# A change to a kernel

A Trainium2 kernel in raw Bass. Each change is traced through the code before it is run; then its result is given, and at the end why.

## The inputs

From the reference program:

~~~python
D_MODEL = 1024
BATCH = 1
SEQ = 512
DEPTH = 2
POOL_WIDTH = D_MODEL // 4
FOURIER_WIDTH = D_MODEL // 4
ATTN_WIDTH = D_MODEL // 2
POOL_WINDOWS = (2, 4, 8, 16)
N_POOL_GROUPS = len(POOL_WINDOWS)
POOL_GROUP_DIM = POOL_WIDTH // N_POOL_GROUPS
N_FOURIER_GROUPS = 4
FOURIER_GROUP_DIM = FOURIER_WIDTH // N_FOURIER_GROUPS
ATTN_HEADS = 4
ATTN_HEAD_DIM = ATTN_WIDTH // (2 * ATTN_HEADS)
ATTN_V_DIM = 2 * ATTN_HEAD_DIM
Q_BLOCK = 128
D_FF = 2816
IN_COLS = POOL_WIDTH + FOURIER_WIDTH + 3 * ATTN_WIDTH
NORM_EPS = 1e-6
HEAD_DIM = 64
N_HEADS_MOBA = 6
N_HEADS_DIL = 6
N_HEADS_MEM = 4
D_MOBA = N_HEADS_MOBA * HEAD_DIM
D_DIL = N_HEADS_DIL * HEAD_DIM
D_MEM = N_HEADS_MEM * HEAD_DIM
D_MIX = D_MOBA + D_DIL + D_MEM
D_IN = 4 * D_MOBA + 4 * D_DIL + 2 * D_MEM
N_MEM = 256
MOBA_BLOCK = 256
MOBA_TOPK = 3
MOBA_Q_CHUNK = 32
DIL_PATTERNS = ((128, 1), (512, 4), (2048, 16))
ROPE_THETA = 10000.0
EPS = 1e-6
_drawn_inputs = setup_inputs
def setup_inputs(seed=0):
    out = dict(first_inputs(seed))
    for name, value in second_inputs(seed + 1).items():
        if name != "x":
            out[name + "_2"] = value
    return out
def setup_inputs(seed=0):
    import zlib
    import numpy as np
    out = dict(_drawn_inputs(seed))
    spreads = {}
    factors = {'mem_2': 2.718, 'norm_g_2': 8.0, 'mem_norm_g_2': 8.0, 'qk_g_2': 8.0}
    for name, (base, spread) in spreads.items():
        noise = np.random.default_rng([zlib.crc32(name.encode()), seed]).standard_normal(out[name].shape)
        drawn = base * np.exp(spread * noise) if base else spread * noise
        out[name] = __import__('jax').numpy.asarray(drawn.astype(out[name].dtype))
    for name, factor in factors.items():
        out[name] = (out[name] * factor).astype(out[name].dtype)
    return out
~~~

## The kernel

This version passes the check below. Parts that the changes do not touch are left out, as marked.

~~~python
from contextlib import ExitStack
import math
import numpy as np
import concourse.bass as bass
from concourse import mybir
F32 = mybir.dt.float32
F32R = mybir.dt.float32r
ALU = mybir.AluOpType
ACT = mybir.ActivationFunctionType
AX_X = mybir.AxisListType.X
P = 128
D = 1024
T = 512
KB = D // P
TB = T // P
LAYERS = 2
# ... lines 17 to 26 left out
OUT_PANELS = 4
LAYER1_PANELS = 2 * FFN_PANELS + MIX_PANELS + OUT_PANELS
GROUPS = 8
LAYER2_PANELS = 2 * GROUPS + OUT_PANELS
BASE2 = LAYERS * LAYER1_PANELS
# ... lines 32 to 43 left out
G_NORM, G_MEM, G_QK, NV2 = 0, 8, 16, 32
# ... lines 45 to 58 left out
NORMED = ("a", "f", "q", "k", "v")
# ... lines 60 to 63 left out
STEPS = 8
MEM_UNITS = 2 * TB
GROUP_PAIRS = GROUPS - 2
UNITS2 = MEM_UNITS + GROUP_PAIRS * TB
class Stage:
    def __init__(self, l, gi, branch):
        self.l, self.gi, self.branch = l, gi, branch
        self.memory = branch is None
        self.last = gi == GROUPS - 1
        if self.memory:
            self.every, self.widths = 1, [256] * MEM_UNITS
            self.u0, self.outs0 = UNITS2 * l, GROUPS * l
        else:
            self.every, self.widths = 2, [P * (b + 1) for b in range(TB)]
            self.u0 = UNITS2 * l + MEM_UNITS + TB * (gi - 2)
            self.outs0 = GROUPS * l + gi
# ... lines 80 to 84 left out
def lagged(here, before, s, lag):
    i = s - lag
    stage = here if i >= 0 else before
    i %= STEPS
    if stage is None or s - lag >= STEPS or i % stage.every:
        return None
    return stage, i // stage.every
def ends_group(u):
    return u % TB == TB - 1
def run_stages(l, step, producer, last=None, tail=None):
# ... lines 95 to 101 stand in the diff
    for s in range(LAG_Y):
        step(None, before, s, tail)
def shape_constants():
    i = np.arange(P)
    consts = np.zeros((P, NC), np.float64)
    consts[:, C_ID * P:(C_ID + 1) * P] = np.eye(P)
# ... lines 108 to 111 left out
    lag = i[:, None] + (T - P) - np.arange(TOE)[None]
    dist = np.abs(lag)
    causal = np.where(lag >= 0, 0.0, MASKED)
    count = ((lag <= 128).astype(int) + (lag % 4 == 0) + (lag % 16 == 0)) * (lag >= 0)
    dilated = np.where(count > 0, np.log(np.maximum(count, 1)), MASKED)
    t = np.arange(T)
    recip = np.zeros((P, 2, T))
    for g, w in enumerate(WINDOWS):
        cnt = np.minimum(t + w - 1 - w // 2 + 1, T) - np.maximum(t - w // 2, 0)
        recip[64 * (g % 2):64 * (g % 2) + 64, g // 2] = 1.0 / cnt
    inv = (10000.0 ** (-np.arange(32, dtype=np.float32) / np.float32(32))).astype(np.float32)
    ang = (t.astype(np.float32)[:, None] * inv[None]).astype(np.float32).astype(np.float64)
    sign = np.where(i % 64 < 32, -1.0, 1.0)[:, None]
    rope = np.stack([np.cos(ang).T[i % 32], sign * np.sin(ang).T[i % 32]], 1)
    c64 = 2 * np.pi * np.outer(np.arange(64), np.arange(64)) / 64
    chan = np.zeros((P, 2, P))
    for g in range(2):
        s = slice(64 * g, 64 * g + 64)
        chan[s, 0, s] = np.cos(c64) / 8
        chan[s, 1, s] = np.sin(c64) / 8
    cs = 2 * np.pi * (np.outer(t, t) % T) / T
    seq = np.stack([np.cos(cs), -np.sin(cs)]) / math.sqrt(T)
# ... lines 134 to 141 left out
def build(nc, x, mem, stream, vecs1, vecs2, final_g, lamv, consts, dist, masks, recip, rope, out):
    ctx = ExitStack()
    with ctx:
# ... lines 145 to 149 left out
        h_hi = sb("h_hi", [P, KB, T], F32R)
        h_lo = sb("h_lo", [P, KB, T], F32R)
# ... lines 152 to 156 left out
        v2_all = sb("v2_all", [P, LAYERS * NV2])
# ... lines 158 to 162 left out
        scale2 = sb("scale2", [P, T])
        eps2 = sb("eps2", [P, T])
        sq = sb("sq", [P, 2, T])
# ... lines 166 to 168 left out
        hraw = sb("hraw", [P, 2, T])
# ... lines 170 to 215 left out
        rope_sb = sb("rope_sb", [P, 2, T], F32, two)
# ... lines 217 to 222 left out
        xs = sb("xs", [P, 2, T], F32, two)
# ... lines 224 to 237 left out
        ps = ctx.enter_context(nc.psum_tensor("ps", [P, 8, 512], F32))
# ... lines 239 to 244 left out
        lo_split = sem("lo_split")
        panel_done = sem("panel_done")
# ... lines 247 to 259 left out
        gate_raw = sem("gate_raw")
# ... lines 261 to 290 left out
        chunk_ready = sem("chunk_ready")
        hn_in = sem("hn_in")
        hn_mm = sem("hn_mm")
        hn_ms = sem("hn_ms")
        hn_rot = sem("hn_rot")
        xs_ready = sem("xs_ready")
        turned = sem("turned")
        hn_guess = sem("hn_guess")
        hn_out = sem("hn_out")
        v_in = sem("v_in")
# ... lines 301 to 303 left out
        g_in = sem("g_in")
# ... lines 305 to 313 left out
        def _(sp):
# ... lines 315 to 322 left out
            def turn(l, gi, j):
                rot = 12 * l + 2 * (gi - 2) + j
                sp.wait_ge(xs_ready, rot + 1)
                if rot:
                    sp.wait_ge(hn_rot, rot)
                for i in range(4):
                    o, n = 32 * i, 32 * (i ^ 1)
                    sp.dma_start(hraw[o:o + 32, 1, :], xs[n:n + 32, j, :]).then_inc(turned, 16)
# ... lines 331 to 352 left out
        def _(pe):
            def three(dst, l_hi, l_lo, r_hi, r_lo, first, last):
                pe.matmul(dst, l_hi, r_hi, start=first, stop=False)
                pe.matmul(dst, l_hi, r_lo, start=False, stop=False)
                return pe.matmul(dst, l_lo, r_hi, start=False, stop=last)
            def panel(p):
                pe.wait_ge(lo_split, p + 1)
            def first_panel(n, p, s):
# ... lines 361 to 368 left out
                mm.then_inc(panel_done, 1)
                pe.wait_ge(square_sum, n + 1)
                pe.matmul(ps[:, SUM_BANK, :], const(C_MEAN), sq[:, 0, :], start=True, stop=True).then_inc(mean_ready, 1)
            def up(p, c, s):
# ... lines 373 to 378 left out
                mm.then_inc(panel_done, 1)
            def down(p, d, s, F, first=False, last=False):
# ... lines 381 to 391 left out
                mm.then_inc(panel_done, 1)
# ... lines 393 to 411 left out
            def project_out(p0, odd, ready, order=range(KB), begun=(0, 0, 0, 0)):
                for j in range(OUT_PANELS):
# ... lines 414 to 421 left out
                    mm.then_inc(panel_done, 1)
# ... lines 423 to 426 left out
            def mixer1(l, n, p0):
                lo0 = NU * l
                def finish(i, mm):
                    mm.then_inc(unit_ready if MIX_UNITS[i][3] is None else panel_done, 1)
# ... lines 431 to 464 left out
                for e in range(2):
# ... lines 466 to 474 left out
                    if e == 0:
                        mm.then_inc(panel_done, 1)
                i += 2
                for j in range(2):
# ... lines 479 to 490 left out
                    if j == 0:
                        mm.then_inc(panel_done, 1)
# ... lines 493 to 551 left out
            def chunk_slices(s):
                return [t[:, s, :].rearrange("p (k g n) -> p k g n", k=KB, g=2) for t in (w_hi, w_lo)]
            def mem_chunk(c, p, act_hi, act_lo, width):
# ... lines 555 to 560 left out
                mm.then_inc(panel_done if c % 2 else chunk_ready, 1)
            def head_mean(G, j, width):
                pe.wait_ge(hn_in, 2 * G + j + 1)
# ... lines 564 to 591 left out
            def attention_step(here, before, s, produce):
                unit = lagged(here, before, s, 0)
                if unit:
                    stage, u = unit
                    if s == 0 and not here.memory:
                        pe.wait_ge(hn_out, GROUPS * here.l + here.gi + 1)
                    if u and stage.memory:
                        pe.wait_ge(t_exp, stage.u0 + u)
                    elif not stage.memory:
                        pe.wait_ge(t_exp if u == 0 and before.memory else t_max, stage.u0 + u)
                    scores(stage, u).then_inc(t_scores, 1)
                unit = lagged(here, before, s, LAG_OUT)
                if unit and ends_group(unit[1]):
                    stage, u = unit
                    pe.wait_ge(t_tlo, stage.u0 + u + 1)
                    if not stage.memory:
                        pe.wait_ge(v_tlo, 7 * stage.l + stage.gi)
                    elif u >= TB:
                        pe.wait_ge(t_y, stage.outs0 + 1)
                    outputs(stage, u).then_inc(t_o, 1)
                unit = lagged(here, before, s, LAG_TR)
                if unit:
                    stage, u = unit
                    pe.wait_ge(t_att, stage.u0 + u + 1)
                    if not stage.memory:
                        pe.wait_ge(t_tlo, stage.u0 + u)
                    elif u >= 2:
                        pe.wait_ge(t_tlo, stage.u0 + u - 1)
                    for h in range(2):
                        for kb in range(stage.widths[u] // P):
                            if stage.memory:
                                n = 256 * h + P * kb
                                dst, src = ps[:, 2 + u % 2, n:n + P], att2[:, h, 256 * (u % 2) + P * kb:256 * (u % 2) + P * kb + P]
                            else:
# ... lines 626 to 667 stand in the diff
            def stack2(l):
                n = 3 * LAYERS + l
                p0 = BASE2 + LAYER2_PANELS * l
                g0 = GROUPS * l
                pe.wait_ge(memh_ready, 8 * (l + 1))
                for c in range(4):
# ... lines 674 to 678 left out
                mem_chunk(0, p0 + 2, h_hi, h_lo, T)
# ... lines 680 to 684 left out
                mem_chunk(1, p0 + 2, h_hi, h_lo, T)
                pe.wait_ge(hn_ms, 2 * g0 + 2)
                head_mean(g0 + 1, 0, T)
                pe.wait_ge(v_in, 7 * l + 1)
                mem_chunk(2, p0 + 2, h_hi, h_lo, T)
                head_mean(g0 + 1, 1, T)
                pe.wait_ge(scale_in, l + 1)
                for c in range(2):
                    for tb in range(2):
                        mm = pe.transpose(ps[:, 4, 256 * tb + P * c:256 * tb + P * c + P],
# ... lines 695 to 700 stand in the diff
                    if s > 3:
                        return
                    g = s // 2
                    if s == 0:
                        panel(p0 + 2 * GROUPS)
                        pe.wait_ge(t_max, UNITS2 * (l + 1))
# ... lines 707 to 709 left out
                def beside_last(s):
                    if s == 2:
                        panel(p0 + 2 * GROUPS + 1)
# ... lines 713 to 716 left out
                run_stages(l, attention_step, producer, beside_last, tail)
                project_out(p0 + 2 * GROUPS, 0, lambda i: pe.wait_ge(y_ready, 8 * l + i + 1), Y_ORDER,
                            (KB - 1, STEPS - 2, 0, 0))
            pe.wait_ge(in_small, 16 * 5)
            pe.wait_ge(lam_in, 1)
            pe.matmul(ps[:, 7, 0:4], newt[0:64, 0, 0:P], hraw[0:64, 0, 0:4],
# ... lines 723 to 732 left out
        def _(act):
            def split(p, s):
                act.wait_ge(raw_ready[s], 8 * (p - s) + 16)
                for half in range(2):
                    c = slice(PANEL // 2 * half, PANEL // 2 * (half + 1))
                    act.activation(w_hi[:, s, c], raw[:, s, c], ACT.Copy).then_inc(hi_split, 1)
            def split_after(p, s):
                act.wait_ge(panel_done, p + 1)
                split(p + 2, s)
            def guesses(src, width, done):
# ... lines 743 to 746 left out
                act.activation(newt[:, 0, w], guess[:, 0, w], ACT.Square).then_inc(done, 1)
            def pair_guesses(width):
# ... lines 749 to 751 left out
                act.activation(newt[:, :, w], guess[:, :, w], ACT.Square).then_inc(hn_guess, 1)
            def gain1(l, at):
                return v1_all[:, NV1 * l + at:NV1 * l + at + KB]
            def gained(n, gain, last_panel=None, odd=0, h_used=False):
                def square(i):
                    slot = (sq[:, 0, :], sq[:, 1, :], hraw[:, 0, :], hraw[:, 1, :],
                            ps[:, 4, :], ps[:, 6, :], ps[:, 7, :], ps[:, 5, :])[i]
                    act.activation(slot, x_sb[:, DONE_ORDER[i], :], ACT.Square).then_inc(square_ready, 1)
                def high(i):
                    m = DONE_ORDER[i]
                    act.activation(h_hi[:, m, :], x_sb[:, m, :], ACT.Copy,
                                   scale=gain[:, m:m + 1]).then_inc(h_hi_ready, 1)
                if h_used:
# ... lines 765 to 767 left out
                    act.wait_ge(panel_done, last_panel + 1)
# ... lines 769 to 779 left out
            def gained2(n, gain, last_panel, h_used):
                def square(i):
                    act.activation(y[:, i, :], x_sb[:, DONE_ORDER[i], :], ACT.Square).then_inc(square_ready, 1)
                def high(i):
                    m = DONE_ORDER[i]
                    act.activation(h_hi[:, m, :], x_sb[:, m, :], ACT.Copy,
                                   scale=gain[:, m:m + 1]).then_inc(h_hi_ready, 1)
# ... lines 787 to 797 left out
            def feed_forward(F, p0, odd, before_two=False):
                def two_silu(i):
                    for e in range(2):
                        split_after(p0 + 2 * i + e, (odd + e) % 2)
                        act.wait_ge(gate_in, FB * F + 2 * i + e + 1)
                        act.activation(hraw[:, e, :], hraw[:, e, :], ACT.Silu).then_inc(silu_ready, 1)
                if F == 0:
                    two_silu(0)
                    act.wait_ge(in_two, 16)
                    act.activation(mem_sqs[:], mem_sb[:], ACT.Square).then_inc(mem_sq, 1)
# ... lines 808 to 813 left out
                    act.activation(newt[:, 1, 0:256], guess[:, 1, 0:256], ACT.Square).then_inc(mem_guess, 1)
# ... lines 815 to 817 left out
                for d in range(DOWN_PANELS - 1):
                    split_after(pd + d, (odd + d) % 2)
                    if before_two and d == 7:
                        load_memory()
                        act.dma_start(mask[:].rearrange("p a n -> p (a n)"), masks).then_inc(in_two, 16)
                        act.dma_start(rope_sb[:].rearrange("p a n -> p (a n)"), rope).then_inc(in_two, 16)
            def mixer1(l, p0):
                act.dma_start(dist_sb[:], dist).then_inc(in_mix, 16)
                act.dma_start(rec_sb[:].rearrange("p a n -> p (a n)"), recip).then_inc(in_mix, 16)
                for i, (kind, c, bank, ends) in enumerate(MIX_UNITS):
# ... lines 828 to 837 left out
                    else:
                        act.wait_ge(panel_done, p0 + ends + 1)
                    src, scale = hraw[:, i % 2, :] if kind in NORMED else ps[:, bank, :], 1.0
# ... lines 841 to 854 left out
                    else:
                        dst, scale = h_hi[:, c, :], gain1(l, G_POOL)[:, c:c + 1]
                    act.activation(dst, src, ACT.Copy, scale=scale).then_inc(unit_hi, 1)
                    if (kind, c) == ("pool", 1):
                        split_after(p0 + ends, (ends + 1) % 2)
                def head_bias(h):
                    if h >= 2:
                        act.wait_ge(s_max, UNITS1 * l + TB * (h - 1))
                    act.activation(bias[:, h % 2, :], dist_sb[:], ACT.Copy, scale=-SLOPES[h]).then_inc(bias_ready, 1)
# ... lines 864 to 867 left out
                for s in range(UNITS1 + 7):
                    if s >= 6 and (s - 6) % TB == TB - 1 and s - 6 < UNITS1:
                        h = (s - 6) // TB
                        act.wait_ge(s_o, 2 * (HEADS1 * l + h + 1))
                        act.activation(sq[:, 0, :], ps[:, 6 + h % 2, :], ACT.Square).then_inc(s_osq, 1)
# ... lines 873 to 884 left out
                    if 3 <= s <= UNITS1 + 2:
# ... lines 886 to 890 left out
                        act.activation(at_hi[:, :, P * b:P * b + P],
                                       ps[:, 4 + u % 2, :].rearrange("p (k n) -> p k n", k=TB),
                                       ACT.Copy).then_inc(s_thi, 1)
                for j in range(OUT_PANELS - 1):
                    split_after(p0 + MIX_PANELS + j, (j + 1) % 2)
            def head_norm_in(j, bank, width, gain):
                w = slice(0, width)
                g = v2_all[:, bass.ds(gain, 1)]
                act.activation(xs[:, j, w], ps[:, bank, w], ACT.Copy, scale=g)
                act.activation(sq[:, j, w], ps[:, bank, w], ACT.Square).then_inc(hn_in, 1)
            def mean_square(i, j, bank, width):
# ... lines 902 to 918 stand in the diff
                unit = lagged(here, before, s, LAG_TR)
                if unit:
                    stage, u = unit
                    b, kbs = u % TB, stage.widths[u] // P
                    act.wait_ge(t_tr, stage.u0 + u + 1)
                    if b == 0 and (u or not stage.memory):
                        act.wait_ge(t_o, stage.outs0 + u // TB)
                    if stage.memory:
# ... lines 927 to 929 left out
                    act.activation(pt_hi[:, :, 0:kbs, P * b:P * b + P], src, ACT.Copy).then_inc(t_thi, 1)
                unit = lagged(here, before, s, 0)
                if unit:
                    stage, u = unit
                    act.wait_ge(t_max, stage.u0 + u + 1)
                    for h in range(2):
                        if stage.memory:
                            w, src = slice(256 * (u % 2), 256 * (u % 2) + 256), ps[:, h, 0:256]
                        else:
                            w = slice(0, stage.widths[u])
                            src = prob2[:, h, w]
# ... lines 941 to 978 stand in the diff
                if l == 0:
                    gained2(3 * LAYERS, fin_g2, p0 - 1, False)
                else:
                    gained2(3 * LAYERS + l, v2_all[:, NV2 * l + G_NORM:NV2 * l + G_NORM + KB], p0 - 1, True)
                qk = NV2 * l + G_QK
                act.wait_ge(panel_done, p0 + 1)
                split(p0 + 2, 0)
                head_norm_in(0, 0, 256, qk)
                head_norm_in(1, 1, 256, qk + 1)
                act.wait_ge(chunk_ready, 2 * g0 + 2)
                act.activation(hraw[:, 0, 0:256], ps[:, 2, 0:256], ACT.Copy)
                act.wait_ge(panel_done, p0 + 2)
                act.activation(hraw[:, 1, 0:256], ps[:, 3, 0:256], ACT.Copy).then_inc(v_in, 1)
                split(p0 + 3, 1)
# ... lines 993 to 996 left out
                act.wait_ge(chunk_ready, 2 * g0 + 3)
                act.wait_ge(hn_out, g0 + 1)
# ... lines 999 to 1003 left out
                act.activation(y[:, 2:4 - l, :], att2[:, n, :], ACT.Square).then_inc(scale_guess, 1)
                act.wait_ge(panel_done, p0 + 3)
                head_norm_in(1, 1, T, qk + 3)
                split(p0 + 4, 0)
                act.wait_ge(hn_ms, 2 * g0 + 4)
                pair_guesses(T)
                act.wait_ge(v_tr, 7 * l + 1)
                for h in range(2):
                    ins = act.activation(
                        vm_hi[:, :, :, h, 64 * h:64 * h + 64],
                        ps[:, 4, :].rearrange("p (t c n) -> p t c n", t=2, c=2)[:, :, :, 64 * h:64 * h + 64], ACT.Copy)
# ... lines 1015 to 1020 stand in the diff
            def load_memory():
                act.dma_start(memn[:].rearrange("p k n -> p (k n)"), mem).then_inc(in_two, 16)
            act.dma_start(x_sb[:].rearrange("p k n -> p (k n)"), x).then_inc(in_x, 16)
            for dst, src in ((cst, consts), (v1_all, vecs1), (v2_all, vecs2), (fin_g, final_g)):
                act.dma_start(dst[:], src).then_inc(in_small, 16)
            act.dma_start(hraw[0:64, 1, 0:8], lamv).then_inc(in_small, 16)
            act.dma_start(mem_sb[:].rearrange("p k n -> p (k n)"), mem).then_inc(in_two, 16)
            for s in range(2):
                split(s, s)
            act.wait_ge(lam_mm, 1)
            act.activation(hraw[:, 1, 8:12], ps[:, 7, 0:4], ACT.Exp).then_inc(lam_exp, 1)
# ... lines 1032 to 1047 left out
        def _(dve):
# ... lines 1049 to 1064 left out
            def add_squares(n):
# ... lines 1066 to 1072 left out
                dve.tensor_tensor(sq[:, 0, :], ps[:, 7, :], sq[:, 0, :], ALU.add).then_inc(square_sum, 1)
            def add_squares2(n, weighted):
                def add(out, i, acc, w):
# ... lines 1076 to 1079 left out
                for i, m in enumerate(DONE_ORDER):
# ... lines 1081 to 1085 left out
                    else:
                        last = i == KB - 1
# ... lines 1088 to 1092 left out
            def update(done, scale, n=None, gain=None, lag=1):
                for i in range(KB + lag):
                    if i < KB:
                        m = DONE_ORDER[i]
                        dve.wait_ge(*done(i))
                        dve.scalar_tensor_tensor(out=x_sb[:, m, :], in0=ps[:, m, :], scalar=scale, in1=x_sb[:, m, :],
                                                 op0=ALU.mult, op1=ALU.add).then_inc(x_ready, 1)
# ... lines 1100 to 1103 left out
            def feed_forward(n, F, p0, o0, next_n, next_gain):
                dve.wait_ge(guess_ready, n + 1)
                newton(T)
                def two_gated(i):
                    for e in range(2):
                        dve.wait_ge(panel_done, p0 + 2 * i + e + 1)
                        c = bass.ds(2 * i + e, 1)
                        dve.tensor_tensor(hraw[:, e, :], ps[:, 2 * e, :], rstd, ALU.mult).then_inc(gate_in, 1)
                        dve.tensor_tensor(sq[:, e, :], ps[:, 2 * e + 1, :], rstd, ALU.mult).then_inc(gate_up_out, 1)
# ... lines 1113 to 1118 left out
                        remainder(hid_lo[:, c, :], sq[:, e:e + 1, :], hid_hi[:, c, :]).then_inc(hid_ready, 1)
                if n == 0:
# ... lines 1121 to 1126 left out
                    dve.tensor_tensor(mem_sqs[:, 0, 0:256], mem_sqs[:, 0, 0:256], mem_sqs[:, 0, 256:512],
                                      ALU.add).then_inc(mem_sq, 1)
# ... lines 1129 to 1152 left out
            def pool_block(l, c):
# ... lines 1154 to 1178 left out
                remainder(m_lo[:, c, :], hraw[:, c, :], m_hi[:, c, :]).then_inc(pooled, 1)
            def mixer1(l, n, p0):
# ... lines 1181 to 1186 left out
                for i, (kind, c, bank, ends) in enumerate(MIX_UNITS):
# ... lines 1188 to 1194 left out
                    if kind in NORMED:
                        if ends is None:
                            dve.wait_ge(unit_ready, READY1 * l + READY_BEFORE[i + 1])
                        else:
                            dve.wait_ge(panel_done, p0 + ends + 1)
# ... lines 1200 to 1230 left out
                for s in range(UNITS1 + 8):
# ... lines 1232 to 1245 left out
                    if 1 <= s <= UNITS1:
# ... lines 1247 to 1255 left out
                        dve.scalar_tensor_tensor(out=att1[:, u % 2, :], in0=prob1[:, u % 2, 1, :],
                                                 scalar=rsum[:, u % 2, 1:2], in1=att1[:, u % 2, :],
                                                 op0=ALU.mult, op1=ALU.add).then_inc(s_att, 1)
# ... lines 1259 to 1264 left out
                    if s >= 8 and (s - 8) % TB == TB - 1 and s - 8 < UNITS1:
# ... lines 1266 to 1273 left out
                        remainder(h_lo[:, 4 + h, :], hraw[:, 0, :], h_hi[:, 4 + h, :]).then_inc(s_y, 1)
                project_out(p0 + MIX_PANELS, 18 * l + KB - 1, n + 1, v1_all[:, NV1 * l + G_FFN2:NV1 * l + G_FFN2 + KB])
            def head_norm(G, width, scales):
                dve.wait_ge(hn_guess, G + 1)
# ... lines 1278 to 1283 left out
            def head_split(width, dst_hi, dst_lo):
# ... lines 1285 to 1287 left out
                remainder(dst_lo[:, :, w], xs[:, :, w], dst_hi[:, :, w]).then_inc(hn_out, 1)
            def attention_step(here, before, s, produce):
                unit = lagged(here, before, s, 0)
                if unit:
# ... lines 1292 to 1296 left out
                    else:
                        dve.wait_ge(t_att, stage.u0 + u - (u == 0 and before.memory))
# ... lines 1299 to 1304 left out
                if here and here.memory and s == 0:
                    dve.wait_ge(panel_done, BASE2 + LAYER2_PANELS * here.l + 4)
                    for c in range(2):
                        ins = dve.tensor_tensor(y[:, 6 + c, :], ps[:, 2 + c, :], scale2[:], ALU.mult)
                    ins.then_inc(gate_raw, 1)
                if here and s == STEPS - 1 and not here.last:
                    head_split(T, qk_hi, qk_lo)
                unit = lagged(here, before, s, LAG_ATT)
                if unit:
                    stage, u = unit
                    o = 256 * (u % 2) if stage.memory else 0
                    w = slice(o, o + stage.widths[u])
                    dve.wait_ge(t_exp, stage.u0 + u + 1)
                    if not stage.memory:
                        dve.wait_ge(t_tr, stage.u0 + u)
                    elif u >= 2:
# ... lines 1321 to 1326 left out
                unit = lagged(here, before, s, LAG_TR)
                if unit:
# ... lines 1329 to 1331 left out
                    if stage.memory:
                        src = ps[:, 2 + u % 2, :].rearrange("p (h k n) -> p h k n", h=2, k=2)
                    else:
                        src = ps[:, 2:4, 0:P * kbs].rearrange("p h (k n) -> p h k n", k=kbs)
                    remainder(pt_lo[:, :, 0:kbs, q], src, pt_hi[:, :, 0:kbs, q]).then_inc(t_tlo, 1)
                unit = lagged(here, before, s, LAG_Y)
                if unit and ends_group(unit[1]):
                    stage, u = unit
# ... lines 1340 to 1346 stand in the diff
                        ins = remainder(vp_lo[:, :, h, c], ps[:, 5, :].rearrange("p (t n) -> p t n", t=TB)[:, :, c],
                                        vp_hi[:, :, h, c])
                    ins.then_inc(v_tlo, 1)
                if here and here.l == 0 and here.gi in (2, 3) and s % 2:
                    k = TB * (here.gi - 2) + s // 2
                    dve.scalar_tensor_tensor(out=x_sb[:, k, :], in0=x_sb[:, k, :], scalar=fin_g[:, k:k + 1],
# ... lines 1353 to 1378 stand in the diff
                for k in range(KB):
                    g = v2_all[:, bass.ds(NV2 * l + G_MEM + k, 1)]
                    dve.tensor_scalar(mh_hi[:, k, :], memn[:, k, :], g, None, ALU.mult)
                    dve.drain()
                    dve.scalar_tensor_tensor(out=mh_lo[:, k, :], in0=memn[:, k, :], scalar=g,
                                             in1=mh_hi[:, k, :].bitcast(F32), op0=ALU.mult,
                                             op1=ALU.subtract).then_inc(memh_ready, 1)
            def stack2(l):
                n = 3 * LAYERS + l
                p0 = BASE2 + LAYER2_PANELS * l
                g0 = GROUPS * l
# ... lines 1390 to 1393 left out
                if l == 0:
                    dve.tensor_scalar(prob2[:, 1, :], ps[:, 6, :], EPS, None, ALU.add)
                    dve.drain()
                    dve.scalar_tensor_tensor(out=prob2[:, 0, :], in0=prob2[:, 1, :], scalar=EPS, in1=ps[:, 4, :],
                                             op0=ALU.mult, op1=ALU.add).then_inc(scale_in, 1)
                else:
                    dve.tensor_scalar(prob2[:, 0, :], ps[:, 6, :], EPS, None, ALU.add).then_inc(scale_in, 1)
# ... lines 1401 to 1403 left out
                head_ms(2 * g0 + 2, 0, 5)
# ... lines 1405 to 1425 left out
                def split_y(i):
                    k = Y_ORDER[i]
                    dve.drain()
                    if i == 0:
                        dve.wait_ge(panel_done, p0 + 2 * GROUPS)
                    dve.tensor_copy(h_hi[:, k, :], y[:, k, :])
                    dve.drain()
                    remainder(h_lo[:, k, :], y[:, k, :], h_hi[:, k, :]).then_inc(y_ready, 1)
# ... lines 1434 to 1438 left out
                if l + 1 < LAYERS:
                    dve.wait_ge(t_o, GROUPS * (l + 1))
# ... lines 1441 to 1450 left out
            dve.tensor_tensor(hraw[0:64, 0, 0:4], hraw[0:64, 1, 0:4], hraw[0:64, 1, 4:8], ALU.mult).then_inc(lam_in, 1)
# ... lines 1452 to 1461 left out
            dve.tensor_tensor(fin_g2[:], fin_g[:], v2_all[:, G_NORM:G_NORM + KB], ALU.mult).then_inc(gains_ready, 1)
# ... lines 1463 to 1481 left out
def blocks(w, cols):
    r, n = w.shape
    return w.reshape(r // P, P, n // cols, cols).transpose(2, 1, 0, 3).reshape(n // cols, P, -1)
def weight_stream(inp, const):
    out = np.zeros((ALL_PANELS + SPARE_PANELS, P, PANEL), np.float32)
    at = 0
    def put(panels):
        nonlocal at
        out[at:at + len(panels), :, :panels.shape[2]] = panels
        at += len(panels)
    def feed_forward(gate, up, down):
        both = np.stack([gate.reshape(D, FB, P), up.reshape(D, FB, P)], 2).reshape(D, 2 * FF)
        put(blocks(both, 2 * P))
        put(down.reshape(DOWN_PANELS, 2, P, D).transpose(0, 2, 1, 3).reshape(DOWN_PANELS, P, PANEL))
    def out_blocks(w):
        put(blocks(w.reshape(D, KB, P)[:, DONE_ORDER].reshape(D, D), 2 * P))
    for l in range(LAYERS):
        feed_forward(inp["ffn1_w_gate"][l], inp["ffn1_w_up"][l], inp["ffn1_w_down"][l])
        w_in = blocks(inp["w_in"][l], 2 * P)
        put(w_in[:4])
        put(const["chan"][None])
        put(w_in[4:6])
        put(const["seq"])
        put(inp["w_in"][l][:, 1536:].reshape(2, KB // 2, P, 512).transpose(0, 2, 1, 3).reshape(2, P, PANEL))
        four = inp["fourier_w"][l].reshape(2, P, 2 * P).transpose(1, 0, 2).reshape(P, 4 * P)
        pool = np.zeros((P, 2, P), np.float32)
# ... lines 1508 to 1510 left out
        put(np.concatenate([four, pool.reshape(P, 2 * P)], 1)[None])
        out_blocks(inp["w_out"][l])
        feed_forward(inp["ffn2_w_gate"][l], inp["ffn2_w_up"][l], inp["ffn2_w_down"][l])
    for l in range(LAYERS):
        w = inp["w_in_2"][l]
        put(blocks(inp["w_mem_kv_2"][l], 2 * P))
        put(blocks(w[:, 3072:3584], 2 * P))
# ... lines 1518 to 1524 stand in the diff
def columns(v):
    return v.reshape(-1, P).T
def kernel(**inputs):
    import concourse.bacc as bacc
    from concourse.bass_utils import run_bass_kernel_spmd as run
    inp = {k: np.asarray(v) for k, v in inputs.items()}
    const = shape_constants()
    start = [0.8 - 0.6 * math.exp(-0.3 * l) for l in range(LAYERS)]
    f = np.float32
    vecs1 = [np.concatenate([
        columns(inp["ffn1_norm"][l]), columns(inp["mix_norm"][l]), columns(inp["ffn2_norm"][l]),
        columns(inp["pool_scale"][l]), columns(inp["attn_head_norm"][l]),
        np.full((P, 1), 1.0 - start[l], f), np.full((P, 1), start[l], f)], 1) for l in range(LAYERS)]
    vecs2 = [np.concatenate([
        columns(inp["norm_g_2"][l]), columns(inp["mem_norm_g_2"][l]),
        np.concatenate([inp["qk_g_2"][l][[5, 5, 4, 4] + 3 * [0, 1] + 3 * [2, 3]].T] * 2, 0)], 1) for l in range(LAYERS)]
    lamv = np.stack([inp[n][l] for a in "qk" for l in range(LAYERS) for n in (f"lam_{a}1", f"lam_{a}2")], 1)
    feature_major = lambda a: a[0].T.reshape(KB, P, -1).transpose(1, 0, 2).reshape(P, -1)
    arrays = {
        "x": feature_major(inp["x"]), "mem": feature_major(inp["mem_2"]),
        "stream": weight_stream(inp, const),
        "vecs1": np.concatenate(vecs1, 1), "vecs2": np.concatenate(vecs2, 1),
# ... lines 1547 to 1550 left out
    arrays = {k: np.ascontiguousarray(v) for k, v in arrays.items()}
# ... lines 1552 to 1560 left out
~~~

## The check

Each version is built for the chip and then run in the instruction-level simulator with its race detector on. The run must end, and the outputs must be finite and agree with the reference within bounds. A version can fail by a data race, a semaphore race, a deadlock, NaN or inf, wrong values, a read of memory that it has not written, or a refusal by the build. The simulator fills memory that was never written with NaN and refuses most reads of bytes that still belong to an earlier tile.

## Change 1, to the kernel above

~~~diff
--- before.py
+++ after.py
@@ -95,7 +95,7 @@
     before = None
     for gi in range(1, GROUPS):
         here = Stage(l, gi, None if gi == 1 else (gi - 2) // 3)
-        produce = producer(l, gi + 1) if gi + 1 < GROUPS else last
+        produce = producer(l, gi) if gi + 1 < GROUPS else last
         for s in range(STEPS):
             step(here, before, s, produce)
         before = here
@@ -626,42 +626,52 @@
                                 dst, src = ps[:, 2 + h, P * kb:P * kb + P], att2[:, h, P * kb:P * kb + P]
                             mm = pe.transpose(dst, src, const(C_ID))
                     mm.then_inc(t_tr, 1)
-                if here and not here.memory and s == 5:
+                if produce:
+                    produce(s)
+                if here and not here.memory and s == 3:
                     pe.wait_ge(v_in, 7 * here.l + here.gi)
                     pe.wait_ge(t_y, GROUPS * here.l + here.gi)
                     for tb in range(TB):
                         mm = pe.transpose(ps[:, 5, P * tb:P * tb + P],
                                           hraw[:, 0, P * tb:P * tb + P], const(C_ID))
                     mm.then_inc(v_tr, 1)
-                if produce:
-                    produce(s)
+            def pieces(p, c, bank, ks):
+                if c == 0 and 0 in ks:
+                    panel(p)
+                w = chunk_slices(p % 2)
+                for k in ks:
+                    mm = three(ps[:, bank, :], w[0][:, k, c, :], w[1][:, k, c, :],
+                               h_hi[:, k, :], h_lo[:, k, :], k == 0, k == KB - 1)
+                if KB - 1 in ks:
+                    mm.then_inc(panel_done if c else chunk_ready, 1)
             def producer(l, gi):
-                G = GROUPS * l + gi
-                p = BASE2 + LAYER2_PANELS * l + 2 * gi
+                base = BASE2 + LAYER2_PANELS * l
+                G = GROUPS * l + gi + 1
+                p_gv = base + 2 * (gi + 1) + 1
+                p_qk = base + 2 * (gi + 2)
+                more = gi + 2 < GROUPS
+                halves = [range(KB // 2), range(KB // 2, KB)]
+                quarters = [range(KB // 4 * i, KB // 4 * (i + 1)) for i in range(4)]
                 def mean(j):
                     pe.matmul(ps[:, 7, :], const(C_HALF), sq[:, j, :], start=True, stop=True).then_inc(hn_mm, 1)
                 def step(s):
-                    c = s // 2
-                    if s == 0:
-                        pe.wait_ge(v_in, 7 * l + gi - 1)
-                    if s == 4:
-                        pe.wait_ge(hn_in, 2 * G + 1)
-                    if s == 6:
-                        pe.wait_ge(hn_ms, 2 * G + 2)
-                    if s % 4 == 0:
-                        panel(p + s // 4)
-                    w = chunk_slices(c // 2)
-                    for k in range(4 * (s % 2), 4 * (s % 2) + 4):
-                        mm = three(ps[:, (4, 6, 4, 7)[c], :], w[0][:, k, c % 2, :], w[1][:, k, c % 2, :],
-                                   h_hi[:, k, :], h_lo[:, k, :], k == 0, k == KB - 1)
-                    if s % 2:
-                        mm.then_inc(panel_done if c % 2 else chunk_ready, 1)
+                    if gi == 1 and s == 0:
+                        pieces(p_gv - 1, 1, 4, range(KB))
                     if s == 2:
-                        pe.wait_ge(hn_in, 2 * G + 1)
-                        pe.wait_ge(gate_raw, 7 * l + gi - 1)
+                        pe.wait_ge(hn_in, 2 * G + 2)
+                    if not more:
+                        pieces(p_gv, s // 4, (6, 4)[s // 4], quarters[s % 4])
+                    elif s < 4:
+                        pieces(p_gv, s // 2, (7, 4)[s // 2], halves[s % 2])
+                    else:
+                        if s == 6:
+                            pe.wait_ge(v_in, 7 * l + gi + 1)
+                        pieces(p_qk, s // 2 - 2, (6, 4)[s // 2 - 2], halves[s % 2])
+                    if s == 2:
+                        if more:
+                            pe.wait_ge(gate_raw, 7 * l + gi + 1)
                         mean(0)
-                    if s == 4:
-                        pe.wait_ge(hn_in, 2 * G + 2)
+                    if s == 3:
                         pe.wait_ge(hn_ms, 2 * G + 1)
                         mean(1)
                 return step
@@ -695,6 +705,7 @@
                                           hraw[:, c, P * tb:P * tb + P], const(C_ID))
                 mm.then_inc(v_tr, 1)
                 mem_chunk(3, p0 + 2, h_hi, h_lo, T)
+                pieces(p0 + 4, 0, 6, range(KB))
                 pe.wait_ge(hn_out, g0 + 2)
                 pe.wait_ge(v_tlo, 7 * l + 1)
                 def tail(s):
@@ -902,17 +913,25 @@
                 w = slice(0, width)
                 act.wait_ge(hn_mm, i + 1)
                 act.activation(ms[:, j, w], ps[:, bank, w], ACT.Identity, bias=eps).then_inc(hn_ms, 1)
-            def gates_out(beside):
-                p = BASE2 + LAYER2_PANELS * beside.l + 2 * (beside.gi + 1)
-                act.wait_ge(panel_done, p + 2)
-                split(p + 3, 1)
-                act.wait_ge(gate_raw, 7 * beside.l + beside.gi + 1)
-                c = beside.gi - 1
-                gate = y[:, c, :] if isinstance(c, int) else y[:, bass.ds(c, 1), :]
-                act.activation(gate, gate, ACT.Silu).then_inc(g_in, 1)
+            def query_out(l, gi):
+                G = GROUPS * l + gi
+                act.wait_ge(chunk_ready, 2 * G + 1)
+                act.activation(sq[:, 0, :], ps[:, 6, :], ACT.Square).then_inc(hn_in, 1)
+                act.wait_ge(hn_out, G)
+                act.activation(xs[:, 0, :], ps[:, 6, :], ACT.Copy,
+                               scale=v2_all[:, bass.ds(NV2 * l + G_QK + 2 * gi, 1)]).then_inc(xs_ready, 1)
+            def key_out(l, gi):
+                p = BASE2 + LAYER2_PANELS * l + 2 * gi
+                act.wait_ge(panel_done, p + 1)
+                act.activation(xs[:, 1, :], ps[:, 4, :], ACT.Copy,
+                               scale=v2_all[:, bass.ds(NV2 * l + G_QK + 2 * gi + 1, 1)]).then_inc(xs_ready, 1)
+                act.activation(sq[:, 1, :], ps[:, 4, :], ACT.Square).then_inc(hn_in, 1)
+                split(p + 2, 0)
+            def second_split(l, gi):
+                p = BASE2 + LAYER2_PANELS * l + 2 * gi + 1
+                act.wait_ge(panel_done, p + 1)
+                split(p + 2, 1)
             def attention_step(here, before, s, produce):
-                if produce:
-                    produce(s)
                 if here and here.memory and s == 3:
                     act.wait_ge(gate_raw, 7 * here.l + 1)
                     act.activation(y[:, 6:8, :], y[:, 6:8, :], ACT.Silu).then_inc(g_in, 1)
@@ -941,38 +960,29 @@
                         ins = act.activation(prob2[:, h, w], src, ACT.Exp, bias=nmx[:, u % 2, h:h + 1],
                                              accum_out=ssum[:, u % 2, h:h + 1])
                     ins.then_inc(t_exp, 1)
-                if produce and s == 4:
-                    produce(s, True)
-                if here and not here.memory and s == 5:
+                if here and not here.last and s == 0:
+                    key_out(here.l, here.gi + 1)
+                if here and here.last and s == 0:
+                    second_split(here.l, here.gi)
+                if here and not here.memory and s == 4:
                     act.wait_ge(v_tr, 7 * here.l + here.gi)
                     for h in range(2):
                         c = slice(64 * h, 64 * h + 64)
                         ins = act.activation(vp_hi[:, :, h, c], ps[:, 5, :].rearrange("p (t n) -> p t n", t=TB)[:, :, c],
                                              ACT.Copy)
                     ins.then_inc(v_thi, 1)
+                if here and here.gi + 2 < GROUPS and s == 4:
+                    second_split(here.l, here.gi + 1)
                 if here and s == 5 and not here.last:
                     act.wait_ge(hn_ms, 2 * (GROUPS * here.l + here.gi + 1) + 2)
                     pair_guesses(T)
-                if here and s == STEPS - 1 and not here.last:
-                    gates_out(here)
+                    act.wait_ge(gate_raw, 7 * here.l + here.gi + 1)
+                    gate = y[:, here.gi - 1, :]
+                    act.activation(gate, gate, ACT.Silu).then_inc(g_in, 1)
+                if here and here.gi + 2 < GROUPS and s == STEPS - 1:
+                    query_out(here.l, here.gi + 2)
             def producer(l, gi):
-                G = GROUPS * l + gi
-                p = BASE2 + LAYER2_PANELS * l + 2 * gi
-                def turn(j):
-                    g = v2_all[:, bass.ds(NV2 * l + G_QK + 2 * gi + j, 1)]
-                    act.activation(xs[:, j, :], ps[:, 4 + 2 * j, :], ACT.Copy, scale=g).then_inc(xs_ready, 1)
-                    act.activation(sq[:, j, :], ps[:, 4 + 2 * j, :], ACT.Square).then_inc(hn_in, 1)
-                def step(s, spare=False):
-                    if s == 2:
-                        act.wait_ge(chunk_ready, 2 * G + 1)
-                        act.wait_ge(hn_out, G)
-                        turn(0)
-                    if s == 4 and spare:
-                        split(p + 2, 0)
-                    elif s == 4:
-                        act.wait_ge(panel_done, p + 1)
-                        turn(1)
-                return step
+                return None
             def stack2(l):
                 p0 = BASE2 + LAYER2_PANELS * l
                 g0 = GROUPS * l
@@ -1015,6 +1025,7 @@
                 ins.then_inc(v_thi, 1)
                 act.wait_ge(panel_done, p0 + 4)
                 split(p0 + 5, 1)
+                query_out(l, 2)
                 run_stages(l, attention_step, producer)
                 for j in range(OUT_PANELS - (l + 1 < LAYERS)):
                     split_after(p0 + 2 * GROUPS + j, j % 2)
@@ -1340,7 +1351,7 @@
                     c = 6 + u // TB if stage.memory else stage.gi - 2
                     dve.wait_ge(t_o, stage.outs0 + u // TB + 1)
                     dve.tensor_tensor(y[:, c, :], y[:, c, :], ps[:, 5, :], ALU.mult).then_inc(t_y, 1)
-                if here and not here.memory and s == 5:
+                if here and not here.memory and s == 4:
                     dve.wait_ge(v_thi, 7 * here.l + here.gi)
                     for h in range(2):
                         c = slice(64 * h, 64 * h + 64)
@@ -1353,26 +1364,34 @@
                                              in1=y[:, 5, :], op0=ALU.mult, op1=ALU.mult)
                 if produce:
                     produce(s)
-                if here and s == STEPS - 1 and not here.last:
-                    dve.wait_ge(panel_done, BASE2 + LAYER2_PANELS * here.l + 2 * (here.gi + 1) + 2)
-                    dve.tensor_tensor(y[:, here.gi - 1, :], ps[:, 7, :], scale2[:], ALU.mult).then_inc(gate_raw, 1)
             def head_ms(i, j, bank):
                 dve.wait_ge(hn_mm, i + 1)
                 dve.tensor_tensor(ms[:, j, :], ps[:, bank, :], eps2[:], ALU.add).then_inc(hn_ms, 1)
             def producer(l, gi):
-                G = GROUPS * l + gi
+                G = GROUPS * l + gi + 1
+                p_gv = BASE2 + LAYER2_PANELS * l + 2 * (gi + 1) + 1
+                more = gi + 2 < GROUPS
+                def rotate(j):
+                    dve.wait_ge(turned, 64 * (12 * l + 2 * (gi - 1) + j + 1))
+                    dve.tensor_tensor(xs[:, j, :], xs[:, j, :], rope_sb[:, 0, :], ALU.mult)
+                    dve.tensor_tensor(hraw[:, 1, :], hraw[:, 1, :], rope_sb[:, 1, :], ALU.mult)
+                    dve.drain()
+                    dve.tensor_tensor(xs[:, j, :], xs[:, j, :], hraw[:, 1, :], ALU.add).then_inc(hn_rot, 1)
                 def step(s):
-                    if s in (3, 5):
-                        j = (s - 3) // 2
-                        head_ms(2 * G + j, j, 7)
-                        dve.wait_ge(turned, 64 * (12 * l + 2 * (gi - 2) + j + 1))
-                        dve.tensor_tensor(xs[:, j, :], xs[:, j, :], rope_sb[:, 0, :], ALU.mult)
-                        dve.tensor_tensor(hraw[:, 1, :], hraw[:, 1, :], rope_sb[:, 1, :], ALU.mult)
-                        dve.drain()
-                        dve.tensor_tensor(xs[:, j, :], xs[:, j, :], hraw[:, 1, :], ALU.add).then_inc(hn_rot, 1)
+                    if s == 1:
+                        rotate(0)
+                    if s == (2 if more else 4):
+                        dve.wait_ge(chunk_ready, 2 * G + 2)
+                        dve.tensor_tensor(y[:, gi - 1, :], ps[:, 7 if more else 6, :], scale2[:], ALU.mult).then_inc(gate_raw, 1)
+                    if s == 3:
+                        head_ms(2 * G, 0, 7)
+                        rotate(1)
+                    if s == 4:
+                        head_ms(2 * G + 1, 1, 7)
+                    if s == (4 if more else STEPS - 1):
+                        dve.wait_ge(panel_done, p_gv + 1)
+                        dve.tensor_tensor(hraw[:, 0, :], ps[:, 4, :], scale2[:], ALU.mult).then_inc(v_in, 1)
                     if s == 6:
-                        dve.wait_ge(chunk_ready, 2 * G + 2)
-                        dve.tensor_tensor(hraw[:, 0, :], ps[:, 4, :], scale2[:], ALU.mult).then_inc(v_in, 1)
                         head_norm(G, T, (0.125, 1.0))
                 return step
             def memory_norm(l):
@@ -1518,7 +1537,7 @@
         for branch in range(2):
             for j in range(3):
                 q, k, v, g = (w[:, 1536 * branch + 384 * i + P * j:][:, :P] for i in range(4))
-                put(blocks(np.concatenate([q, k, v, g], 1), 2 * P))
+                put(blocks(np.concatenate([q, k, g, v], 1), 2 * P))
         out_blocks(inp["w_out_2"][l])
     assert at == ALL_PANELS
     return out
~~~

### Trace

1. Hunks in order.
 - `run_stages`: `producer(l, gi)` replaces `producer(l, gi + 1)`.
 - PE step: `produce(s)` moves ahead of the v transposes, which move from s=5 to s=3 (bank 5, `hraw[:, 0]`, `t_y`, `v_tr`).
 - PE: new `pieces`. The producer now does next-group g and v (banks 7/4, or 6/4 when `not more`), group gi+2 q and k (banks 6/4), and means in bank 7.
 - `stack2` PE: q of group 2 goes to bank 6 early.
 - ACT: `query_out`, `key_out` and `second_split` replace `gates_out` and the producer. v copy at s=4, silu at s=5.
 - `stack2` ACT: `query_out(l, 2)`.
 - DVE: v remainder at s=4. The producer rotates at s=1 and 3, writes the gate at s=2 or 4 and v at s=4 or 7.
 - Stream: each group's columns become q, k, g, v.

2. Does the stream order match? The second panel of each group now holds g then v. `pieces(p_gv, 0, ...)` is c=0, read by DVE into `y[:, gi - 1, :]`. c=1 goes to bank 4 and is read into `hraw[:, 0, :]` as v. Both agree with `[q, k, g, v]`.

3. `chunk_ready` and `panel_done` counts, l=0. The memory part gives four `chunk_ready`. `pieces(p0 + 4, 0, 6, ...)` makes 5, and `query_out(0, 2)` waits 2·2+1 = 5. In stage 1, s=1, g makes 6, and DVE waits 2G+2 = 6 with G=2. k at s=0 makes `panel_done` p0+5, which is `key_out(0, 2)`'s p+1. v at s=3 makes p0+6 = p_gv+1. Stage 6 has G=7: g brings `chunk_ready` to 16, and v brings `panel_done` to p0+16. Counts agree.

4. Weight slots. BASE2 and LAYER2_PANELS=20 are even, so `p % 2` puts q/k panels in slot 0 and g/v panels in slot 1. `key_out` refills slot 0 after `panel_done >= p + 1`; `second_split` refills slot 1 the same way. At the last stage, s=0, it splits p0+17. No refill overtakes its reader.

5. Bank 4 in a middle stage, gi=3 (G=4). k of group 4 was written in stage 2, s=6 and 7. ACT's `key_out` at stage 3, s=0 copies it and then squares it, giving `hn_in` 2G+2 = 10. PE waits for 10 at s=2 before v enters bank 4. DVE reads v at s=4 (`v_in`), and PE waits `v_in, 7 * l + gi + 1` at s=6. Closed by those two waits.

6. Bank 7, gi=3. g at s=0 follows the earlier means: PE has waited for `hn_out` 8l+4, and `head_norm` and `head_split` come after both `head_ms` on DVE. Mean 0 at s=2 comes after `gate_raw`, and mean 1 after `hn_ms` 2G+1. Ordered.

7. Is bank 6 free for the early q in `stack2`? `scale_in` covers the DVE reads of bank 6. The bank used by `head_mean` stands in lines left out. Its first uses come before the `scale_in` wait, so bank 6 is unlikely there, but that is not shown.

8. Bank 6, gi=3. q of group 5 starts at s=4. The previous reader is `query_out`'s Copy for group 4, issued at stage 2, s=7. `key_out`'s Square comes later on the same ACT queue, which the Trainium skill's PSUM page describes as strict FIFO, and its `hn_in` 2G+2 is awaited by PE at s=2. The s=2 wait closes this one.

9. Bank 6 when `more` is false: gi=6, G=8l+7. The write becomes `pieces(p_gv, s // 4, (6, 4)[s // 4], quarters[s % 4])`, so g enters bank 6 at s=0, two steps before the `hn_in, 2 * G + 2` wait. The bank holds q of group 7, produced in stage 5, s=4 and 5. Its readers are in `query_out(l, 7)`, called on ACT at the end of stage 5, s=7: a Square, then `act.wait_ge(hn_out, G)` with G = 8l+7, then the Copy of `ps[:, 6, :]` into `xs[:, 0, :]`, signalled by `xs_ready`.

10. Which PE wait could cover that Copy?
 - At stage 6, s=0, `pe.wait_ge(hn_out, GROUPS * here.l + here.gi + 1)` is also 8l+7. One DVE increment, `head_split` in stage 5, s=7, releases both engines, so it orders neither behind the other.
 - The score wait is `t_max` of stage 5's last unit (i=6), whose work precedes `query_out`.
 - The transpose waits are `t_att`, resting on an exp no later than s=6, and `t_tlo` of an earlier unit. ACT issues that unit's `t_thi` before `query_out`.
 - `panel(p_gv)` waits `lo_split` of p0+15. ACT splits that panel in `second_split(l, 6)` at stage 5, s=4, ahead of `query_out`.
 - `xs_ready` is awaited by SP only, and its effect reaches DVE through `rotate(0)` at stage 6, s=1. PE waits on nothing derived from it at s=0.

 Nothing therefore puts the first `start=True` matmul into bank 6 after ACT's read. The PSUM page of the Trainium skill calls a TensorE write against a ScalarE read of one bank and quadrant a collision. If the write wins, g also replaces q under the Copy.

11. Could the PE work at s=0 still make it safe? PE issues scores and perhaps transposes before `produce(0)`, which is a delay and gives no order. The race is present on every run of both layers, whether or not the times overlap.

12. v transposes at s=3. For gi=2, PE waits `t_y` 8l+2, the output of memory unit 7, which DVE makes at step LAG_Y−1. With LAG_Y=4 that is s=3, before any wait on PE's s=4. With 5, DVE would first wait at s=4 for `t_scores` of a unit PE has not issued, and the two would hang. The lags stand in lines left out. The guard `if s > 3: return` in `tail` hints at more than four drain steps but does not settle it.

13. `hraw` and `xs`. DVE's v write into `hraw[:, 0]` at s=4 follows its own wait on `v_thi`, which follows `v_tr`. The first turn into `hraw[:, 1]` follows `query_out(l, 2)`, issued after ACT's `v_tr` wait. `rotate` waits 64·(12l+2(gi−1)+j+1), which matches SP's `rot` for group gi+1. These hold.

14. Forecast. The bank 6 reuse in stage 6, s=0 is unordered against `query_out`'s Copy in printed code, so a data race is expected. A hang at stage 2 would be met earlier but rests on an unseen constant, so it ranks second.

Verdict before the run: it fails with a data race (chance of passing: 13 in 100).

### Result

The version failed with a data race.

~~~text
PsumBankConflict: PSUM bank conflict (core 0): PE WRITE(ps) and the earlier Activation READ(ps) both use PSUM bank 6, partitions 0-31, and nothing orders them: the earlier instruction is Activation instruction #922 and engine PE is only synchronized with Activation instructions through #920.
Prior Instruction I-10431 : ACT Activation wait:S[hn_out]>=7 out=[dt.float32@xs_set:[[1024, 128], [1, 512]]] in=[dt.float32@ps_set+3072:[[4096, 128], [1, 512]], 0, dt.float32@v2_all_set+30:[[64, 128], [1, 1]], 0] func=ActivationFunctionType.Copy  update:S[xs_ready]++1
Current Instruction I-6877 :  PE Matmult wait:S[lo_split]>=180 out=[dt.float32@ps_set+3072:[[4096, 128], [1, 512]]] in=[dt.float32r@h_hi_set:[[4096, 128], [1, 512]], dt.float32r@w_hi_set+2048:[[4096, 128], [1, 128]]] start_tensor_calc=True stop_tensor_calc=False tile_size=(128, 128) tile_position=(0, 0) 
~~~

## Trying a fix

Steps 9 and 10 found this fault. The message's Activation #922, waiting `hn_out` >= 7 and incrementing `xs_ready`, is `query_out(0, 7)`'s Copy. PE, behind `lo_split` >= 180, starts g in bank 6, ordered only through #920. A wait on `xs_ready` must precede it.

~~~diff
--- before.py
+++ after.py
@@ -660,4 +660,6 @@
                     if s == 2:
                         pe.wait_ge(hn_in, 2 * G + 2)
+                    if not more and s == 0:
+                        pe.wait_ge(xs_ready, 12 * l + 2 * gi - 1)
                     if not more:
                         pieces(p_gv, s // 4, (6, 4)[s // 4], quarters[s % 4])
~~~

`query_out(l, 7)` brings `xs_ready` to 12l + 11, which is 12l + 2·6 - 1, so its Copy precedes g in both layers. That Copy needs only work issued before PE's stage 6 wait, so no new cycle appears. The later `key_out` increment follows on ACT. Middle stages are covered by `hn_in`. The remaining risk is a hidden fault in the last stage, the output projection or layer 1, whose banks stand partly in left-out lines. Chance of passing: 84 in 100.

The patched version passed the check.

The run confirms that the wait closes the reported race and that both layers end cleanly in the simulator; the patched version was not run on a chip. It cures the fault: `xs_ready` counts the Copy itself, and the change stays whole. The wait holds stage 6's first g matmuls, and what PE issues after them, behind that Copy and behind the Square ahead of it on ACT.

## Why change 1 failed

The deciding rule, in the message and in the Trainium skill's PSUM page, is that two engines' accesses to one bank and quadrant must be ordered. Before the change, `turn(1)` copied bank 6 before its Square, and PE waited for that Square by `hn_in, 2 * G + 2` at s=4, ahead of the bank's next write. A chip could be harmed: if the two overlap, that raises `PSUM_COLLISION` and the Copy can read wrong data, and a write landing first replaces q.

The trace in hindsight. The forecast before the first run was right. Steps 9 and 10 decided it, and they hold. The message prints the bank, the Copy and the matmul; the stage and the shared release are read from the code. Step 12's possible hang rested on the left-out value of LAG_Y; the patched version keeps the same transposes at s=3 and ends, so that doubt closes for the simulator. Step 7 rested on an unprinted `head_mean` bank; the early `pieces(p0 + 4, 0, 6, range(KB))` also stands in the patched version, and no conflict was reported there. The same race for `l` = 1 follows from the code but was never run unpatched, since the check stopped at the first.

To carry over. When a change makes any stage of a pipelined producer write a PSUM bank at another step or in another order, as the last stage does here, check that the first write is ordered after the last read of the bank by another engine. A semaphore whose one increment releases both reader and writer does not by itself order them.
